# A change to a kernel

A Trainium2 kernel in Tile. Each change is traced through the code before it is run; then its result is given, and at the end why.

## The inputs

From the reference program:

~~~python
D_MODEL = 2048
BATCH = 1
SEQ = 256
DEPTH = 1
CHUNK = 64
Q_BLOCK = 128
CONV_WIDTH = D_MODEL // 2
ATTN_WIDTH = D_MODEL - CONV_WIDTH
CONV_KERNEL = 31
N_HEADS = 8
V_HEAD_DIM = ATTN_WIDTH // N_HEADS
QK_HEAD_DIM = V_HEAD_DIM // 2
D_FF = 5632
N_MOD = 9
IN_WIDTH = 2 * CONV_WIDTH + 3 * ATTN_WIDTH
EPS = 1e-6
NEG_INF = -1e30
kernel_name = 'hybrid_conformer_diffattn_macaron_block'
_drawn_inputs = setup_inputs
def setup_inputs(seed: int = 0) -> dict:
    key = jax.random.key(seed)
    ks = jax.random.split(key, 26)
    f32 = jnp.float32
    D, L = D_MODEL, DEPTH
    def nrm(k, shape, std):
        return jax.random.normal(k, shape, f32) * std
    return {
        'x': nrm(ks[0], (BATCH, SEQ, D), 1.0),
        'c': nrm(ks[1], (BATCH, D), 1.0),
        'w_ada': nrm(ks[2], (L, D, N_MOD * D), 0.5 * D ** -0.5),
        'b_ada': nrm(ks[3], (L, N_MOD * D), 0.01),
        'g_pre': 1.0 + nrm(ks[4], (L, 3, D), 0.02),
        'g_post': 1.0 + nrm(ks[5], (L, 3, D), 0.02),
        'w_ffn1_gate': nrm(ks[6], (L, D, D_FF), D ** -0.5),
        'w_ffn1_up': nrm(ks[7], (L, D, D_FF), D ** -0.5),
        'w_ffn1_down': nrm(ks[8], (L, D_FF, D), D_FF ** -0.5),
        'w_in': nrm(ks[9], (L, D, IN_WIDTH), D ** -0.5),
        'b_in_conv': nrm(ks[10], (L, 2 * CONV_WIDTH), 0.02),
        'w_dw': nrm(ks[11], (L, CONV_KERNEL, CONV_WIDTH), CONV_KERNEL ** -0.5),
        'b_dw': nrm(ks[12], (L, CONV_WIDTH), 0.02),
        'conv_ln_g': 1.0 + nrm(ks[13], (L, CONV_WIDTH), 0.02),
        'conv_ln_b': nrm(ks[14], (L, CONV_WIDTH), 0.02),
        'lam_q1': nrm(ks[15], (L, QK_HEAD_DIM), 0.1),
        'lam_k1': nrm(ks[16], (L, QK_HEAD_DIM), 0.1),
        'lam_q2': nrm(ks[17], (L, QK_HEAD_DIM), 0.1),
        'lam_k2': nrm(ks[18], (L, QK_HEAD_DIM), 0.1),
        'subln_g': 1.0 + nrm(ks[19], (L, V_HEAD_DIM), 0.02),
        'w_out': nrm(ks[20], (L, CONV_WIDTH + ATTN_WIDTH, D), (CONV_WIDTH + ATTN_WIDTH) ** -0.5),
        'w_ffn2_gate': nrm(ks[21], (L, D, D_FF), D ** -0.5),
        'w_ffn2_up': nrm(ks[22], (L, D, D_FF), D ** -0.5),
        'w_ffn2_down': nrm(ks[23], (L, D_FF, D), D_FF ** -0.5),
    }
def setup_inputs(seed=0):
    import zlib
    import numpy as np
    out = dict(_drawn_inputs(seed))
    spreads = {}
    factors = {'b_ada': 3.969,
     'g_pre': 6.218,
     'g_post': 7.78,
     'b_in_conv': 22.445,
     'b_dw': 8.0,
     'conv_ln_g': 36.788,
     'conv_ln_b': 37.711,
     'lam_q1': 4.996,
     'lam_k1': 6.773,
     'lam_q2': 5.318,
     'lam_k2': 8.0,
     'subln_g': 34.344}
    for name, (base, spread) in spreads.items():
        noise = np.random.default_rng([zlib.crc32(name.encode()), seed]).standard_normal(out[name].shape)
        drawn = base * np.exp(spread * noise) if base else spread * noise
        out[name] = __import__('jax').numpy.asarray(drawn.astype(out[name].dtype))
    for name, factor in factors.items():
        out[name] = (out[name] * factor).astype(out[name].dtype)
    return out
~~~

## The kernel

This version passes the check below.

~~~python
import math
from contextlib import ExitStack
import concourse.bass as bass
import concourse.tile as tile
from concourse import mybir
from concourse.masks import make_identity
from concourse._compat import with_exitstack
F32 = mybir.dt.float32
F32R = mybir.dt.float32r
AF = mybir.ActivationFunctionType
ALU = mybir.AluOpType
AX = mybir.AxisListType
PSUM = bass.MemoryType.PSUM
P = 128
D = 2048
S = 256
NT = S // P
NK = D // P
DFF = 5632
NFF = DFF // P
CW = 1024
NC_ = CW // P
KW = 31
NH = 8
DH = 64
EPS = 1e-6
NEG = -1e30
LAM_INIT = 0.8 - 0.6 * math.exp(-0.3 * 0)
SCALE = DH ** -0.5
NMOD = 9
C_C = 0
C_BADA = C_C + NK
C_GPRE = C_BADA + NMOD * NK
C_GPOST = C_GPRE + 3 * NK
C_BIN = C_GPOST + 3 * NK
C_WDW = C_BIN + 2 * NC_
C_BDW = C_WDW + NC_ * KW
C_LNG = C_BDW + NC_
C_LNB = C_LNG + NC_
C_SUB = C_LNB + NC_
C_END = C_SUB + 1
FF_GROUPS = [(0, 12), (12, 24), (24, 36), (36, 44)]
NF = (7, 2, 2)
EVERY1 = 1.4
TAPS = 3
@with_exitstack
def block_kernel(ctx: ExitStack, tc: tile.TileContext, x, cols, lamv, wada,
                 wk1, wg1, wu1, wd1, wkc, wqk, wv, wo, wk2, wg2, wu2, wd2, out):
    nc = tc.nc
    pool = lambda name, bufs, **k: ctx.enter_context(tc.tile_pool(name=name, bufs=bufs, **k))
    cp = pool("const", 1)
    rawp = pool("raw", 5)
    hip = pool("hi", 5)
    lop = pool("lo", 5)
    bp = pool("big", 36)
    tp = pool("tmp", 6)
    sp = pool("small", 4)
    vpp = pool("vpad", 8)
    ps = pool("ps", 8, space=PSUM)
    n_name = [0]
    def nm(s):
        n_name[0] += 1
        return f"{s}_{n_name[0]}"
    def bank():
        return ps.tile([P, 512], F32, tag="ps", name=nm("ps"))
    def big(dt=F32):
        return bp.tile([P, 512], dt, tag="big", name=nm("big"))
    def tmp(dt=F32):
        return tp.tile([P, 512], dt, tag="tmp", name=nm("tmp"))
    def small(n, tag):
        return sp.tile([P, n], F32, tag=tag, name=nm(tag))
    par = cp.tile([P, C_END], F32, tag="par", name="par")
    nc.sync.dma_start(par, cols)
    xt = [cp.tile([P, D], F32, tag=f"x{t}", name=f"x{t}") for t in range(NT)]
    for u in range(2):
        for t in range(NT):
            cs = slice(u * 1024, (u + 1) * 1024)
            nc.sync.dma_start(xt[t][:, cs], x[t * P:(t + 1) * P, cs])
    ident = cp.tile([P, P], F32, tag="ident", name="ident")
    make_identity(nc, ident)
    zero = cp.tile([P, 512], F32R, tag="zero", name="zero")
    nc.vector.memset(zero.bitcast(F32), 0.0)
    csil = cp.tile([P, NK], F32, tag="csil", name="csil")
    nc.scalar.activation(csil, par[:, C_C:C_C + NK], AF.Silu)
    crow = cp.tile([P, D], F32, tag="crow", name="crow")
    gs = cp.tile([P, 3 * NK], F32, tag="gs", name="gs")
    sh = cp.tile([P, 3 * NK], F32, tag="sh", name="sh")
    gt = cp.tile([P, 3 * NK], F32, tag="gt", name="gt")
    def rows_of(col4):
        b = bank()
        for j in range(4):
            nc.tensor.transpose(b[:, j * P:(j + 1) * P], col4[:, j:j + 1].broadcast_to([P, P]), ident)
        return b
    for u in range(4):
        nc.vector.tensor_copy(crow[:, u * 512:(u + 1) * 512], rows_of(csil[:, u * 4:(u + 1) * 4]))
    fill = []
    n_fill = [0]
    def load(src, w=2048):
        raw = rawp.tile([P, 2048], F32, tag="raw", name=nm("raw"))
        nc.sync.dma_start(raw[:, :w], src)
        return raw
    def split(raw, half, w=1024):
        r = raw[:, half * w:(half + 1) * w]
        hi = hip.tile([P, 1024], F32R, tag="hi", name=nm("hi"))
        nc.scalar.copy(hi[:, :w], r)
        lo = lop.tile([P, 1024], F32R, tag="lo", name=nm("lo"))
        ins = nc.vector.tensor_tensor(out=lo[:, :w], in0=r, in1=hi[:, :w].bitcast(F32), op=ALU.subtract)
        if fill:
            with tc.issue_after(ins.ins):
                for f in fill[:n_fill[0]]:
                    f()
            del fill[:n_fill[0]]
        return hi, lo
    def split_act(v, w=512):
        hi = big(F32R)
        nc.scalar.copy(hi[:, :w], v[:, :w])
        lo = big(F32R)
        nc.vector.tensor_tensor(out=lo[:, :w], in0=v[:, :w], in1=hi[:, :w].bitcast(F32),
                                op=ALU.subtract)
        return hi, lo
    def ada_chunk(m, kt):
        raw = load(wada[m * NK + kt])
        acc = small(1, "acc")
        nc.vector.scalar_tensor_tensor(out=raw, in0=raw, scalar=1.0, in1=crow, op0=ALU.mult, op1=ALU.mult,
                                       accum_out=acc)
        l, kind = divmod(m, 3)
        c0 = l * NK + kt
        bias = par[:, C_BADA + m * NK + kt:C_BADA + m * NK + kt + 1]
        if kind == 0:
            nc.vector.tensor_tensor(out=sh[:, c0:c0 + 1], in0=acc, in1=bias, op=ALU.add)
        else:
            dst, g = (gs, C_GPRE) if kind == 1 else (gt, C_GPOST)
            if kind == 1:
                nc.vector.tensor_scalar(out=acc, in0=acc, scalar1=1.0, scalar2=None, op0=ALU.add)
            nc.vector.scalar_tensor_tensor(out=dst[:, c0:c0 + 1], in0=acc, scalar=bias,
                                           in1=par[:, g + c0:g + c0 + 1], op0=ALU.add, op1=ALU.mult)
    def ada_list(ms):
        for m in ms:
            for kt in range(NK):
                ada_chunk(m, kt)
                yield
    def rsqrt_of(ss, n, width, mul):
        red = small(width, f"rs{width}")
        nc.vector.reduce_sum(red, ss, axis=AX.X)
        return rsqrt_tail(red, n, width, mul)
    def rsqrt_tail(red, n, width, mul):
        k = 1.0 / (mul * mul)
        nc.vector.tensor_scalar(out=red, in0=red, scalar1=k / n, scalar2=k * EPS,
                                op0=ALU.mult, op1=ALU.add)
        sq = small(width, f"sq{width}")
        nc.scalar.activation(sq, red, AF.Sqrt)
        r = small(width, f"ri{width}")
        nc.vector.reciprocal(r, sq)
        return r
    def pre_norm(l, xn, h, kt):
        b = bank()
        for t in range(NT):
            src = xn[t][kt // 4]
            o = (kt % 4) * P
            nc.tensor.transpose(b[:, t * P:(t + 1) * P], src[:, o:o + P], ident)
        v = tmp()
        c = l * NK + kt
        nc.vector.tensor_scalar(out=v[:, :S], in0=b[:, :S], scalar1=gs[:, c:c + 1], scalar2=sh[:, c:c + 1],
                                op0=ALU.mult, op1=ALU.add)
        if kt % 2 == 0:
            h.append((big(F32R), big(F32R)))
        hi, lo = h[-1]
        cs = slice((kt % 2) * S, (kt % 2 + 1) * S)
        nc.scalar.copy(hi[:, cs], v[:, :S])
        nc.vector.tensor_tensor(out=lo[:, cs], in0=v[:, :S], in1=hi[:, cs].bitcast(F32), op=ALU.subtract)
    def scaled(src, r):
        xn = []
        for t in range(NT):
            row = []
            for u in range(4):
                b = big()
                nc.vector.tensor_scalar(out=b, in0=src[t][:, u * 512:(u + 1) * 512],
                                        scalar1=r[:, t:t + 1], scalar2=None, op0=ALU.mult)
                row.append(b)
            xn.append(row)
        return xn
    def sums_of_x():
        ss = small(NT * 4, "ssx").rearrange("p (t u) -> p t u", u=4)
        for t in range(NT):
            for u in range(4):
                j = tmp()
                nc.scalar.activation(j, xt[t][:, u * 512:(u + 1) * 512], AF.Square,
                                     accum_out=ss[:, t, u:u + 1])
        return ss
    def mm3(o, a, b, first, last):
        (ah, al), (bh, bl) = a, b
        nc.tensor.matmul(o, ah, bh, start=first, stop=False)
        nc.tensor.matmul(o, ah, bl, start=False, stop=False)
        nc.tensor.matmul(o, al, bh, start=False, stop=last)
    def s_tiles(srcs, h):
        raws = [load(s) for s in srcs]
        banks = [bank() for _ in srcs]
        for half in range(2):
            parts = [split(r, half) for r in raws]
            for k8 in range(8):
                kt = half * 8 + k8
                hh, hl = h[kt // 2]
                cs = slice((kt % 2) * S, (kt % 2 + 1) * S)
                for (wh, wl), b in zip(parts, banks):
                    ws = slice(k8 * P, (k8 + 1) * P)
                    mm3(b[:, :S], (wh[:, ws], wl[:, ws]), (hh[:, cs], hl[:, cs]), kt == 0, kt == NK - 1)
        return banks
    class Front:
        def __init__(self, w, h, n):
            self.w, self.h, self.n = w, h, n
            self.per = 2048 // (2 * n * P)
            self.banks = [bank() for _ in range(n)]
            for b in self.banks:
                nc.tensor.matmul(b, zero[:, :P], zero, start=True, stop=False)
        def step(self, kt):
            n, per = self.n, self.per
            if kt % per == 0:
                self.raw = load(self.w[kt // per], per * 2 * n * P)
            hh, hl = self.h[kt // 2]
            cs = slice((kt % 2) * S, (kt % 2 + 1) * S)
            w = max(n * P, 1024) if per > 1 else n * P
            for half in range(2):
                o = (kt % per) * 2 * n * P + half * n * P
                if o % w == 0:
                    self.wh, self.wl = split(self.raw, o // w, w)
                for j in range(n):
                    ws = slice(o % w + j * P, o % w + (j + 1) * P)
                    b = self.banks[j][:, half * S:(half + 1) * S]
                    nc.tensor.matmul(b, self.wh[:, ws], hh[:, cs], start=False, stop=False)
                    nc.tensor.matmul(b, self.wh[:, ws], hl[:, cs], start=False, stop=False)
                    nc.tensor.matmul(b, self.wl[:, ws], hh[:, cs], start=False,
                                     stop=half == 1 and kt == NK - 1)
        def tiles(self, j):
            b = self.banks[j]
            return b[:, :S], b[:, S:]
    def m_unit(srcs, acts):
        banks = [bank() for _ in range(NT)]
        n = len(acts)
        for ci, s in enumerate(srcs):
            raw = load(s)
            for half in range(2):
                wh, wl = split(raw, half)
                for j in range(2):
                    k = ci * 4 + half * 2 + j
                    ah, al, o = acts[k]
                    ws = slice(j * 512, (j + 1) * 512)
                    for t in range(NT):
                        cs = slice(o + t * P, o + (t + 1) * P)
                        mm3(banks[t], (ah[:, cs], al[:, cs]), (wh[:, ws], wl[:, ws]), k == 0, k == n - 1)
        return banks
    def m_evac(g, n_g, u, banks, y, l, ss):
        for t in range(NT):
            if g == 0:
                y[t][u] = big()
                nc.scalar.copy(y[t][u], banks[t])
            else:
                nc.vector.tensor_tensor(out=y[t][u], in0=banks[t], in1=y[t][u], op=ALU.add)
            if g == n_g - 1:
                j = tmp()
                nc.scalar.activation(j, y[t][u], AF.Square, accum_out=ss[:, t, u:u + 1])
        if g == n_g - 1:
            gb = rows_of(gt[:, l * NK + 4 * u:l * NK + 4 * (u + 1)])
            for t in range(NT):
                nc.vector.tensor_tensor(out=y[t][u], in0=y[t][u], in1=gb, op=ALU.mult)
    def residual(y, ss, mul, final=False):
        ry = rsqrt_of(ss, D, NT, mul)
        ssx = small(NT * 4, "ssx").rearrange("p (t u) -> p t u", u=4)
        for u in range(4):
            for t in range(NT):
                xs = xt[t][:, u * 512:(u + 1) * 512]
                o = tmp() if final else xs
                nc.vector.scalar_tensor_tensor(out=o, in0=y[t][u], scalar=ry[:, t:t + 1], in1=xs,
                                               op0=ALU.mult, op1=ALU.add)
                if final:
                    nc.sync.dma_start(out[t * P:(t + 1) * P, u * 512:(u + 1) * 512], o)
                else:
                    j = tmp()
                    nc.scalar.activation(j, xs, AF.Square, accum_out=ssx[:, t, u:u + 1])
        return ssx
    def ffn(l, h, front, wg, wu, wd, bg, every):
        y = [[None] * 4 for _ in range(NT)]
        ss = small(NT * 4, "ssy").rearrange("p (t u) -> p t u", u=4)
        n = 0
        for gi, (f0, f1) in enumerate(FF_GROUPS):
            acts = []
            for f in range(f0, f1):
                if f % 2 == 0:
                    mh, ml = big(F32R), big(F32R)
                if f < NF[l]:
                    bgt, bup = front.tiles(f)
                else:
                    bgt = s_tiles([wg[f]], h)[0]
                    bup = s_tiles([wu[f]], h)[0]
                    n += 2
                o = (f % 2) * S
                sg = tmp()
                nc.scalar.activation(sg[:, :S], bgt[:, :S], AF.Silu)
                v = tmp()
                nc.vector.tensor_tensor(out=v[:, :S], in0=bup[:, :S], in1=sg[:, :S], op=ALU.mult)
                nc.scalar.copy(mh[:, o:o + S], v[:, :S])
                nc.vector.tensor_tensor(out=ml[:, o:o + S], in0=v[:, :S], in1=mh[:, o:o + S].bitcast(F32),
                                        op=ALU.subtract)
                acts.append((mh, ml, o))
                while bg is not None and n >= every:
                    n -= every
                    next(bg, None)
            for u in range(4):
                banks = m_unit([wd[c, u] for c in range(f0 // 4, f1 // 4)], acts)
                m_evac(gi, len(FF_GROUPS), u, banks, y, l, ss)
                n += (f1 - f0) // 4
                while bg is not None and n >= every:
                    n -= every
                    next(bg, None)
        return y, ss
    def ffn_phase(l, xn, wk, wg, wu, wd, bg, every):
        h = []
        if l:
            for kt in range(NK):
                pre_norm(l, xn, h, kt)
        front = Front(wk, h, NF[l])
        for kt in range(NK):
            if not l:
                ada_chunk(1, kt)
                ada_chunk(0, kt)
                pre_norm(l, xn, h, kt)
            front.step(kt)
        return ffn(l, h, front, wg, wu, wd, bg, every)
    rx = rsqrt_of(sums_of_x(), D, NT, 1.0)
    bg = ada_list((2, 3, 4, 6, 7, 5))
    y, ss = ffn_phase(0, scaled(xt, rx), wk1, wg1, wu1, wd1, bg, EVERY1)
    ssx = residual(y, ss, 0.5)
    lv = cp.tile([P, 4, DH], F32, tag="lv", name="lv")
    nc.sync.dma_start(lv.rearrange("p a b -> p (a b)"), lamv.partition_broadcast(P))
    onesc = cp.tile([P, P], F32, tag="onesc", name="onesc")
    nc.gpsimd.memset(onesc, 1.0 / CW)
    dist = cp.tile([P, 3 * P], F32, tag="dist", name="dist")
    nc.gpsimd.iota(dist[:, 0:P], pattern=[[-1, P]], base=0, channel_multiplier=1,
                   allow_small_or_imprecise_dtypes=True)
    nc.gpsimd.iota(dist[:, P:3 * P], pattern=[[-1, 2 * P]], base=P, channel_multiplier=1,
                   allow_small_or_imprecise_dtypes=True)
    nc.scalar.activation(dist, dist, AF.Abs)
    nlam = cp.tile([P, 1], F32, tag="nlam", name="nlam")
    lprod = cp.tile([P, 2, DH], F32, tag="lprod", name="lprod")
    lred = cp.tile([P, 2], F32, tag="lred", name="lred")
    nc.vector.tensor_tensor(out=lprod, in0=lv[:, 0::2, :], in1=lv[:, 1::2, :], op=ALU.mult)
    nc.vector.reduce_sum(lred, lprod, axis=AX.X)
    nc.scalar.activation(lred, lred, AF.Exp)
    nc.vector.tensor_tensor(out=nlam, in0=lred[:, 1:2], in1=lred[:, 0:1], op=ALU.subtract)
    nc.vector.tensor_scalar(out=nlam, in0=nlam, scalar1=-LAM_INIT, scalar2=None, op0=ALU.add)
    rx = rsqrt_of(ssx, D, NT, 1.0)
    xn = scaled(xt, rx)
    h = []
    for kt in range(NK):
        pre_norm(1, xn, h, kt)
    front = Front(wkc, h, NF[1])
    for kt in range(NK):
        front.step(kt)
    co = [big() for _ in range(NC_ // 2)]
    cot = lambda c: co[c // 2][:, (c % 2) * S:(c % 2 + 1) * S]
    vps = []
    def tap(c, j):
        w = par[:, C_WDW + c * KW + j:C_WDW + c * KW + j + 1]
        if j == 0:
            nc.vector.tensor_scalar(out=cot(c), in0=vps[c][:, 0:S], scalar1=w,
                                    scalar2=par[:, C_BDW + c:C_BDW + c + 1], op0=ALU.mult, op1=ALU.add)
        else:
            nc.vector.scalar_tensor_tensor(out=cot(c), in0=vps[c][:, j:j + S], scalar=w, in1=cot(c),
                                           op0=ALU.mult, op1=ALU.add)
    n_fill[0] = TAPS
    for c in range(NC_):
        if c < NF[1]:
            ba, bgg = front.tiles(c)
        else:
            ba = s_tiles([wqk[c - NF[1]]], h)[0]
            bgg = s_tiles([wqk[NC_ - 2 * NF[1] + c]], h)[0]
        sg = tmp()
        nc.scalar.activation(sg[:, :S], bgg[:, :S], AF.Sigmoid,
                             bias=par[:, C_BIN + NC_ + c:C_BIN + NC_ + c + 1])
        vp = vpp.tile([P, S + KW - 1], F32, tag="vp", name=nm("vp"))
        nc.gpsimd.memset(vp[:, 0:KW - 1], 0.0)
        nc.vector.scalar_tensor_tensor(out=vp[:, KW - 1:], in0=ba[:, :S],
                                       scalar=par[:, C_BIN + c:C_BIN + c + 1], in1=sg[:, :S],
                                       op0=ALU.add, op1=ALU.mult)
        vps.append(vp)
        if c % 2:
            fill += [lambda c=c_, j=j: tap(c, j) for j in range(KW) for c_ in (c - 1, c)]
    aTs = []
    qk = {}
    for hd in range(NH):
        next(bg, None)
        next(bg, None)
        if hd % 2 == 0:
            q2, k2 = big(), big()
        o = (hd % 2) * S
        bq = s_tiles([wqk[2 * (NC_ - NF[1]) + hd]], h)[0]
        nc.scalar.copy(q2[:, o:o + S], bq[:, :S])
        bk = s_tiles([wqk[2 * (NC_ - NF[1]) + NH + hd]], h)[0]
        nc.scalar.copy(k2[:, o:o + S], bk[:, :S])
        slope = 2.0 ** (-8.0 * (hd + 1.0) / NH)
        bT = None
        aT = big()
        a_s = []
        for qt in range(NT):
            nk = P * (qt + 1)
            dd = dist[:, 0:P] if qt == 0 else dist[:, P:3 * P]
            p = tmp().rearrange("p (m k) -> p m k", m=2)
            for m in range(2):
                b = bank()
                pr = slice(m * DH, (m + 1) * DH)
                nc.tensor.matmul(b[:, :nk], q2[pr, o + qt * P:o + (qt + 1) * P], k2[pr, o:o + nk],
                                 start=True, stop=True)
                nc.vector.scalar_tensor_tensor(out=p[:, m, :nk], in0=dd, scalar=-slope / SCALE,
                                               in1=b[:, :nk], op0=ALU.mult, op1=ALU.add)
            nc.gpsimd.memset(p[0:64, :, nk - 64:nk], NEG)
            mx = small(2, "mx")
            nc.vector.reduce_max(mx, p[:, :, :nk], axis=AX.X)
            nc.vector.tensor_scalar(out=mx, in0=mx, scalar1=-SCALE, scalar2=None, op0=ALU.mult)
            sm = small(2, "sm")
            for m in range(2):
                nc.scalar.activation(p[:, m, :nk], p[:, m, :nk], AF.Exp, bias=mx[:, m:m + 1],
                                     scale=SCALE, accum_out=sm[:, m:m + 1])
            nc.vector.reciprocal(sm, sm)
            nc.vector.tensor_scalar(out=p[:, 1, :nk], in0=p[:, 1, :nk], scalar1=sm[:, 1:2],
                                    scalar2=nlam, op0=ALU.mult, op1=ALU.mult)
            nc.vector.scalar_tensor_tensor(out=p[:, 0, :nk], in0=p[:, 0, :nk], scalar=sm[:, 0:1],
                                           in1=p[:, 1, :nk], op0=ALU.mult, op1=ALU.add)
            a_s.append(p)
        bT = bank()
        for n, (qt, kt) in enumerate(((0, 0), (1, 0), (1, 1))):
            nc.tensor.transpose(bT[:, n * P:(n + 1) * P], a_s[qt][:, 0, kt * P:(kt + 1) * P], ident)
        nc.scalar.copy(aT[:, :3 * P], bT[:, :3 * P])
        aTs.append(aT)
    v = [[None] * 2 for _ in range(NT)]
    hacts = [(h[kt // 2][0], h[kt // 2][1], (kt % 2) * S) for kt in range(NK)]
    for u in range(2):
        banks = m_unit([wv[kq, u] for kq in range(4)], hacts)
        for t in range(NT):
            v[t][u] = big()
            nc.scalar.copy(v[t][u], banks[t])
    y = [[None] * 4 for _ in range(NT)]
    ss = small(NT * 4, "ssy").rearrange("p (t u) -> p t u", u=4)
    acts = []
    for hp in range(NH // 2):
        bo = bank()
        for j in range(2):
            hd = 2 * hp + j
            vs = lambda t: v[t][hd // 4][:, (hd % 4) * P:(hd % 4 + 1) * P]
            nc.tensor.matmul(bo[:, j * S:j * S + P], aTs[hd][:, 0:P], vs(0), start=True, stop=True)
            nc.tensor.matmul(bo[:, j * S + P:(j + 1) * S], aTs[hd][:, P:2 * P], vs(0), start=True, stop=False)
            nc.tensor.matmul(bo[:, j * S + P:(j + 1) * S], aTs[hd][:, 2 * P:3 * P], vs(1), start=False, stop=True)
        o = tmp()
        nc.scalar.activation(o, bo, AF.Square)
        red = small(4, "rs4")
        nc.vector.reduce_sum(red, o.rearrange("p (a b) -> p a b", b=P), axis=AX.X)
        r = rsqrt_tail(red, P, 4, 1.0)
        on = tmp()
        nc.vector.tensor_tensor(out=on.rearrange("p (a b) -> p a b", b=P),
                                in0=bo.rearrange("p (a b) -> p a b", b=P),
                                in1=r.rearrange("p (a b) -> p a b", b=1).broadcast_to([P, 4, P]), op=ALU.mult)
        b2 = bank()
        for n in range(4):
            nc.tensor.transpose(b2[:, n * P:(n + 1) * P], on[:, n * P:(n + 1) * P], ident)
        ya = tmp()
        nc.vector.tensor_scalar(out=ya, in0=b2, scalar1=par[:, C_SUB:C_SUB + 1], scalar2=1.0 - LAM_INIT,
                                op0=ALU.mult, op1=ALU.mult)
        yh, yl = split_act(ya)
        acts += [(yh, yl, 0), (yh, yl, S)]
    for u in range(4):
        banks = m_unit([wo[2 + kq, u] for kq in range(2)], acts)
        m_evac(0, 2, u, banks, y, 1, ss)
    for _ in bg:
        pass
    for f in fill:
        f()
    fill.clear()
    def channel_mean(tiles):
        acc = tmp()
        nc.vector.tensor_tensor(out=acc, in0=tiles[0], in1=tiles[1], op=ALU.add)
        for i in range(2, len(tiles)):
            nc.vector.tensor_tensor(out=acc, in0=acc, in1=tiles[i], op=ALU.add)
        b = bank()
        nc.tensor.matmul(b[:, :S], onesc, acc[:, 0:S], start=True, stop=False)
        nc.tensor.matmul(b[:, :S], onesc, acc[:, S:2 * S], start=False, stop=True)
        return b
    mu = channel_mean(co)
    var_acc = tmp()
    for i, t_ in enumerate(co):
        for j in range(2):
            nc.vector.tensor_tensor(out=t_[:, j * S:(j + 1) * S], in0=t_[:, j * S:(j + 1) * S],
                                    in1=mu[:, :S], op=ALU.subtract)
        if i == 0:
            nc.scalar.activation(var_acc, t_, AF.Square)
        else:
            q = tmp()
            nc.scalar.activation(q, t_, AF.Square)
            nc.vector.tensor_tensor(out=var_acc, in0=var_acc, in1=q, op=ALU.add)
    vb = bank()
    nc.tensor.matmul(vb[:, :S], onesc, var_acc[:, 0:S], start=True, stop=False)
    nc.tensor.matmul(vb[:, :S], onesc, var_acc[:, S:2 * S], start=False, stop=True)
    rln = tmp()
    nc.vector.tensor_scalar(out=rln[:, :S], in0=vb[:, :S], scalar1=EPS, scalar2=None, op0=ALU.add)
    nc.scalar.activation(rln[:, S:2 * S], rln[:, :S], AF.Sqrt)
    nc.vector.reciprocal(rln[:, :S], rln[:, S:2 * S])
    acts = []
    for i, t_ in enumerate(co):
        for j in range(2):
            c = 2 * i + j
            v = t_[:, j * S:(j + 1) * S]
            nc.vector.scalar_tensor_tensor(out=v, in0=v, scalar=par[:, C_LNG + c:C_LNG + c + 1],
                                           in1=rln[:, :S], op0=ALU.mult, op1=ALU.mult)
            nc.scalar.activation(v, v, AF.Silu, bias=par[:, C_LNB + c:C_LNB + c + 1])
        yh, yl = split_act(t_)
        acts += [(yh, yl, 0), (yh, yl, S)]
    for u in range(4):
        banks = m_unit([wo[kq, u] for kq in range(2)], acts)
        m_evac(1, 2, u, banks, y, 1, ss)
    ssx = residual(y, ss, 1.0)
    rx = rsqrt_of(ssx, D, NT, 1.0)
    y, ss = ffn_phase(2, scaled(xt, rx), wk2, wg2, wu2, wd2, ada_list((8,)), 6)
    residual(y, ss, 0.5, final=True)
def _layout(i):
    import numpy as np
    c = np.ascontiguousarray
    col = lambda a: a.reshape(-1, P).T
    w_ada = i["w_ada"][0]
    b_ada = i["b_ada"][0]
    wdw = i["w_dw"][0].reshape(KW, NC_, P).transpose(2, 1, 0).reshape(P, NC_ * KW)
    cols = np.concatenate(
        [col(i["c"][0]), col(b_ada), col(i["g_pre"][0]), col(i["g_post"][0]), col(i["b_in_conv"][0]), wdw,
         col(i["b_dw"][0]), col(i["conv_ln_g"][0]), col(i["conv_ln_b"][0]), col(i["subln_g"][0])], axis=1)
    lamv = np.concatenate([i["lam_q1"][0], i["lam_k1"][0], i["lam_q2"][0], i["lam_k2"][0]])
    s_blocks = lambda w: c(w.reshape(NK, P, -1, P).transpose(2, 1, 0, 3)).reshape(-1, P, 2048)
    m_blocks = lambda w: c(w.reshape(-1, 4, P, w.shape[1] // 512, 512).transpose(0, 3, 2, 1, 4)).reshape(
        -1, w.shape[1] // 512, P, 2048)
    def front(a, b, n):
        per = 2048 // (2 * n * P)
        w = np.concatenate([a[:, :n * P], b[:, :n * P]], axis=1)
        return c(w.reshape(NK // per, per, P, 2 * n * P).transpose(0, 2, 1, 3)).reshape(NK // per, P, -1)
    w_in = i["w_in"][0]
    return {
        "x": c(i["x"][0]),
        "cols": c(cols),
        "lamv": c(lamv),
        "wada": c(w_ada.T).reshape(NMOD * NK, P, D),
        "wk1": front(i["w_ffn1_gate"][0], i["w_ffn1_up"][0], NF[0]),
        "wg1": s_blocks(i["w_ffn1_gate"][0]),
        "wu1": s_blocks(i["w_ffn1_up"][0]),
        "wd1": m_blocks(i["w_ffn1_down"][0]),
        "wkc": front(w_in[:, :CW], w_in[:, CW:2 * CW], NF[1]),
        "wqk": s_blocks(np.concatenate([w_in[:, NF[1] * P:CW], w_in[:, CW + NF[1] * P:4 * CW]], axis=1)),
        "wv": m_blocks(w_in[:, 4 * CW:]),
        "wo": m_blocks(i["w_out"][0]),
        "wk2": front(i["w_ffn2_gate"][0], i["w_ffn2_up"][0], NF[2]),
        "wg2": s_blocks(i["w_ffn2_gate"][0]),
        "wu2": s_blocks(i["w_ffn2_up"][0]),
        "wd2": m_blocks(i["w_ffn2_down"][0]),
    }
def kernel(**inputs):
    import numpy as np
    import concourse.bacc as bacc
    from concourse.bass_utils import run_bass_kernel_spmd
    nc = bacc.Bacc("TRN2", target_bir_lowering=False, num_devices=1)
    arrays, args = {}, []
    for name, a in _layout({k: np.asarray(v) for k, v in inputs.items()}).items():
        arrays[f"in_{name}"] = a
        args.append(nc.dram_tensor(f"in_{name}", a.shape, mybir.dt.from_np(a.dtype), kind="ExternalInput").ap())
    args.append(nc.dram_tensor("out_0", (S, D), F32, kind="ExternalOutput").ap())
    with tile.TileContext(nc) as tc:
        block_kernel(tc, *args)
    r = run_bass_kernel_spmd(nc, [arrays], core_ids=[0])
    return r.results[0]["out_0"].reshape(1, S, D)
~~~

## The check

Each version is built for the chip and then run in the instruction-level simulator with its race detector on. The run must end, and the outputs must be finite and agree with the reference within bounds. A version can fail by a data race, a semaphore race, a deadlock, NaN or inf, wrong values, a read of memory that it has not written, or a refusal by the build. The simulator fills memory that was never written with NaN and refuses most reads of bytes that still belong to an earlier tile. Tile gives a tile its slot at its first write; tiles of one tag take their slots in the order in which the code first writes them, while other ready work may be reordered; a deadlock over slots is found when the kernel is built.

## Change 1, to the kernel above

~~~diff
--- before.py
+++ after.py
@@ -187,11 +187,15 @@
                 nc.scalar.activation(j, xt[t][:, u * 512:(u + 1) * 512], AF.Square,
                                      accum_out=ss[:, t, u:u + 1])
         return ss
+    last_mm = [None]
     def mm3(o, a, b, first, last):
         (ah, al), (bh, bl) = a, b
         nc.tensor.matmul(o, ah, bh, start=first, stop=False)
         nc.tensor.matmul(o, ah, bl, start=False, stop=False)
-        nc.tensor.matmul(o, al, bh, start=False, stop=last)
+        last_mm[0] = nc.tensor.matmul(o, al, bh, start=False, stop=last)
+    def behind(f, *a):
+        with tc.issue_after(last_mm[0].ins):
+            f(*a)
     def s_tiles(srcs, h):
         raws = [load(s) for s in srcs]
         banks = [bank() for _ in srcs]
@@ -233,10 +237,12 @@
         def tiles(self, j):
             b = self.banks[j]
             return b[:, :S], b[:, S:]
-    def m_unit(srcs, acts):
+    def m_unit(srcs, acts, hooks={}):
         banks = [bank() for _ in range(NT)]
-        n = len(acts)
+        n = 4 * len(srcs)
         for ci, s in enumerate(srcs):
+            if ci in hooks:
+                hooks[ci]()
             raw = load(s)
             for half in range(2):
                 wh, wl = split(raw, half)
@@ -384,92 +390,125 @@
         vps.append(vp)
         if c % 2:
             fill += [lambda c=c_, j=j: tap(c, j) for j in range(KW) for c_ in (c - 1, c)]
-    aTs = []
-    qk = {}
+    w_q, w_k = wqk[2 * (NC_ - NF[1]):], wqk[2 * (NC_ - NF[1]) + NH:]
+    qk, prob, aTs = {}, {}, {}
+    den = cp.tile([P, NH * NT], F32, tag="den", name="den")
+    def project(w, hd, i):
+        if (hd // 2, i) not in qk:
+            qk[hd // 2, i] = big()
+        o = (hd % 2) * S
+        nc.scalar.copy(qk[hd // 2, i][:, o:o + S], s_tiles([w[hd]], h)[0][:, :S])
+    def softmax(hd):
+        q2, k2 = qk[hd // 2, 0], qk[hd // 2, 1]
+        o = (hd % 2) * S
+        slope = 2.0 ** (-8.0 * (hd + 1.0) / NH)
+        qts = ((0, 0, P), (1, P, 3 * P))
+        p = []
+        for m in range(2):
+            pr = slice(m * DH, (m + 1) * DH)
+            b = bank()
+            for qt, c0, c1 in qts:
+                nc.tensor.matmul(b[:, c0:c1], q2[pr, o + qt * P:o + (qt + 1) * P], k2[pr, o:o + c1 - c0],
+                                 start=True, stop=True)
+            pm = big()
+            nc.vector.scalar_tensor_tensor(out=pm[:, :3 * P], in0=dist, scalar=-slope / SCALE,
+                                           in1=b[:, :3 * P], op0=ALU.mult, op1=ALU.add)
+            for qt, c0, c1 in qts:
+                nc.gpsimd.memset(pm[0:64, c1 - 64:c1], NEG)
+            p.append(pm)
+        mx = small(4, "mx")
+        for m in range(2):
+            for qt, c0, c1 in qts:
+                nc.vector.reduce_max(mx[:, 2 * qt + m:2 * qt + m + 1], p[m][:, c0:c1], axis=AX.X)
+        nc.vector.tensor_scalar(out=mx, in0=mx, scalar1=-SCALE, scalar2=None, op0=ALU.mult)
+        d0 = den[:, hd * NT:(hd + 1) * NT]
+        d1 = small(2, "sm")
+        for m, d in ((0, d0), (1, d1)):
+            for qt, c0, c1 in qts:
+                nc.scalar.activation(p[m][:, c0:c1], p[m][:, c0:c1], AF.Exp,
+                                     bias=mx[:, 2 * qt + m:2 * qt + m + 1], scale=SCALE,
+                                     accum_out=d[:, qt:qt + 1])
+        f = small(2, "sf")
+        nc.vector.reciprocal(f, d1)
+        nc.vector.scalar_tensor_tensor(out=f, in0=f, scalar=nlam, in1=d0, op0=ALU.mult, op1=ALU.mult)
+        for qt, c0, c1 in qts:
+            nc.vector.scalar_tensor_tensor(out=p[0][:, c0:c1], in0=p[1][:, c0:c1], scalar=f[:, qt:qt + 1],
+                                           in1=p[0][:, c0:c1], op0=ALU.mult, op1=ALU.add)
+        prob[hd] = p
+    def flip(hd):
+        b = bank()
+        for n in range(3):
+            nc.tensor.transpose(b[:, n * P:(n + 1) * P], prob[hd][0][:, n * P:(n + 1) * P], ident)
+        aTs[hd] = prob[hd][1]
+        nc.scalar.copy(aTs[hd][:, :3 * P], b[:, :3 * P])
+    v = {}
+    heads = {}
+    acts = []
+    def values(u, hooks):
+        hacts = [(h[kt // 2][0], h[kt // 2][1], (kt % 2) * S) for kt in range(NK)]
+        banks = m_unit([wv[kq, u] for kq in range(4)], hacts, hooks)
+        for t in range(NT):
+            v[t, u] = big()
+            nc.scalar.copy(v[t, u], banks[t])
+    def mix_values(u):
+        bs = []
+        sq = small(8, "rs8")
+        for hp in (0, 1):
+            bo = bank()
+            for j in range(2):
+                e = 2 * hp + j
+                a = aTs[4 * u + e]
+                vs = lambda t: v[t, u][:, e * P:(e + 1) * P]
+                nc.tensor.matmul(bo[:, j * S:j * S + P], a[:, 0:P], vs(0), start=True, stop=True)
+                nc.tensor.matmul(bo[:, j * S + P:(j + 1) * S], a[:, P:2 * P], vs(0), start=True, stop=False)
+                nc.tensor.matmul(bo[:, j * S + P:(j + 1) * S], a[:, 2 * P:3 * P], vs(1), start=False, stop=True)
+            o = tmp()
+            nc.scalar.activation(o, bo, AF.Square)
+            nc.vector.reduce_sum(sq[:, 4 * hp:4 * hp + 4], o.rearrange("p (a b) -> p a b", b=P), axis=AX.X)
+            bs.append(bo)
+        rd = small(8, "rd8")
+        nc.vector.reciprocal(rd, den[:, 8 * u:8 * (u + 1)])
+        nc.vector.tensor_tensor(out=sq, in0=sq, in1=rd, op=ALU.mult)
+        nc.vector.tensor_tensor(out=sq, in0=sq, in1=rd, op=ALU.mult)
+        r = rsqrt_tail(sq, P, 8, 1.0)
+        nc.vector.tensor_tensor(out=r, in0=r, in1=rd, op=ALU.mult)
+        for hp in (0, 1):
+            on = tmp()
+            nc.vector.tensor_tensor(
+                out=on.rearrange("p (a b) -> p a b", b=P), in0=bs[hp].rearrange("p (a b) -> p a b", b=P),
+                in1=r[:, 4 * hp:4 * hp + 4].rearrange("p (a b) -> p a b", b=1).broadcast_to([P, 4, P]),
+                op=ALU.mult)
+            heads[u, hp] = on
+    def head_acts(u):
+        for hp in (0, 1):
+            b = bank()
+            for n in range(4):
+                nc.tensor.transpose(b[:, n * P:(n + 1) * P], heads[u, hp][:, n * P:(n + 1) * P], ident)
+            ya = tmp()
+            nc.vector.tensor_scalar(out=ya, in0=b, scalar1=par[:, C_SUB:C_SUB + 1], scalar2=1.0 - LAM_INIT,
+                                    op0=ALU.mult, op1=ALU.mult)
+            yh, yl = split_act(ya)
+            acts.extend([(yh, yl, 0), (yh, yl, S)])
     for hd in range(NH):
         next(bg, None)
         next(bg, None)
-        if hd % 2 == 0:
-            q2, k2 = big(), big()
-        o = (hd % 2) * S
-        bq = s_tiles([wqk[2 * (NC_ - NF[1]) + hd]], h)[0]
-        nc.scalar.copy(q2[:, o:o + S], bq[:, :S])
-        bk = s_tiles([wqk[2 * (NC_ - NF[1]) + NH + hd]], h)[0]
-        nc.scalar.copy(k2[:, o:o + S], bk[:, :S])
-        slope = 2.0 ** (-8.0 * (hd + 1.0) / NH)
-        bT = None
-        aT = big()
-        a_s = []
-        for qt in range(NT):
-            nk = P * (qt + 1)
-            dd = dist[:, 0:P] if qt == 0 else dist[:, P:3 * P]
-            p = tmp().rearrange("p (m k) -> p m k", m=2)
-            for m in range(2):
-                b = bank()
-                pr = slice(m * DH, (m + 1) * DH)
-                nc.tensor.matmul(b[:, :nk], q2[pr, o + qt * P:o + (qt + 1) * P], k2[pr, o:o + nk],
-                                 start=True, stop=True)
-                nc.vector.scalar_tensor_tensor(out=p[:, m, :nk], in0=dd, scalar=-slope / SCALE,
-                                               in1=b[:, :nk], op0=ALU.mult, op1=ALU.add)
-            nc.gpsimd.memset(p[0:64, :, nk - 64:nk], NEG)
-            mx = small(2, "mx")
-            nc.vector.reduce_max(mx, p[:, :, :nk], axis=AX.X)
-            nc.vector.tensor_scalar(out=mx, in0=mx, scalar1=-SCALE, scalar2=None, op0=ALU.mult)
-            sm = small(2, "sm")
-            for m in range(2):
-                nc.scalar.activation(p[:, m, :nk], p[:, m, :nk], AF.Exp, bias=mx[:, m:m + 1],
-                                     scale=SCALE, accum_out=sm[:, m:m + 1])
-            nc.vector.reciprocal(sm, sm)
-            nc.vector.tensor_scalar(out=p[:, 1, :nk], in0=p[:, 1, :nk], scalar1=sm[:, 1:2],
-                                    scalar2=nlam, op0=ALU.mult, op1=ALU.mult)
-            nc.vector.scalar_tensor_tensor(out=p[:, 0, :nk], in0=p[:, 0, :nk], scalar=sm[:, 0:1],
-                                           in1=p[:, 1, :nk], op0=ALU.mult, op1=ALU.add)
-            a_s.append(p)
-        bT = bank()
-        for n, (qt, kt) in enumerate(((0, 0), (1, 0), (1, 1))):
-            nc.tensor.transpose(bT[:, n * P:(n + 1) * P], a_s[qt][:, 0, kt * P:(kt + 1) * P], ident)
-        nc.scalar.copy(aT[:, :3 * P], bT[:, :3 * P])
-        aTs.append(aT)
-    v = [[None] * 2 for _ in range(NT)]
-    hacts = [(h[kt // 2][0], h[kt // 2][1], (kt % 2) * S) for kt in range(NK)]
-    for u in range(2):
-        banks = m_unit([wv[kq, u] for kq in range(4)], hacts)
-        for t in range(NT):
-            v[t][u] = big()
-            nc.scalar.copy(v[t][u], banks[t])
+        project(w_q, hd, 0)
+        if hd >= 1:
+            behind(softmax, hd - 1)
+        if hd >= 2:
+            behind(flip, hd - 2)
+        project(w_k, hd, 1)
+    for _ in bg:
+        pass
+    values(0, {1: lambda: behind(softmax, NH - 1), 2: lambda: behind(flip, NH - 2)})
+    values(1, {0: lambda: behind(flip, NH - 1), 2: lambda: behind(mix_values, 0)})
+    behind(mix_values, 1)
+    behind(head_acts, 0)
     y = [[None] * 4 for _ in range(NT)]
     ss = small(NT * 4, "ssy").rearrange("p (t u) -> p t u", u=4)
-    acts = []
-    for hp in range(NH // 2):
-        bo = bank()
-        for j in range(2):
-            hd = 2 * hp + j
-            vs = lambda t: v[t][hd // 4][:, (hd % 4) * P:(hd % 4 + 1) * P]
-            nc.tensor.matmul(bo[:, j * S:j * S + P], aTs[hd][:, 0:P], vs(0), start=True, stop=True)
-            nc.tensor.matmul(bo[:, j * S + P:(j + 1) * S], aTs[hd][:, P:2 * P], vs(0), start=True, stop=False)
-            nc.tensor.matmul(bo[:, j * S + P:(j + 1) * S], aTs[hd][:, 2 * P:3 * P], vs(1), start=False, stop=True)
-        o = tmp()
-        nc.scalar.activation(o, bo, AF.Square)
-        red = small(4, "rs4")
-        nc.vector.reduce_sum(red, o.rearrange("p (a b) -> p a b", b=P), axis=AX.X)
-        r = rsqrt_tail(red, P, 4, 1.0)
-        on = tmp()
-        nc.vector.tensor_tensor(out=on.rearrange("p (a b) -> p a b", b=P),
-                                in0=bo.rearrange("p (a b) -> p a b", b=P),
-                                in1=r.rearrange("p (a b) -> p a b", b=1).broadcast_to([P, 4, P]), op=ALU.mult)
-        b2 = bank()
-        for n in range(4):
-            nc.tensor.transpose(b2[:, n * P:(n + 1) * P], on[:, n * P:(n + 1) * P], ident)
-        ya = tmp()
-        nc.vector.tensor_scalar(out=ya, in0=b2, scalar1=par[:, C_SUB:C_SUB + 1], scalar2=1.0 - LAM_INIT,
-                                op0=ALU.mult, op1=ALU.mult)
-        yh, yl = split_act(ya)
-        acts += [(yh, yl, 0), (yh, yl, S)]
     for u in range(4):
-        banks = m_unit([wo[2 + kq, u] for kq in range(2)], acts)
+        banks = m_unit([wo[2 + kq, u] for kq in range(2)], acts, {1: lambda: behind(head_acts, 1)} if u == 0 else {})
         m_evac(0, 2, u, banks, y, 1, ss)
-    for _ in bg:
-        pass
     for f in fill:
         f()
     fill.clear()
~~~

### Trace

1. The diff, hunk by hunk.
- `mm3` stores its third matmul in `last_mm[0]`. New `behind` runs a function under `tc.issue_after(last_mm[0].ins)`. No memory is touched.
- `m_unit` gains `hooks`, called before `load(s)`, and takes `n = 4 * len(srcs)` in place of `len(acts)`.
- The head loop is replaced. `project` fills `qk` tiles in tag `big`. `softmax` uses two banks, two `big` tiles, small tags `mx` (now 4 wide), `sm`, `sf`, and the new const tile `den`. `flip` uses one bank and writes into `prob[hd][1]`.
- The value section becomes `values`, `mix_values` (tags `rs8`, `rd8`, `sq8`, `ri8`, two banks, `tmp`) and `head_acts` (one bank at a time, `tmp`, four `big`).
- `for _ in bg` moves ahead of `values(0, ...)`. The first output unit gets a hook at `ci == 1`.

2. `n = 4 * len(srcs)`. FFN groups: 12 acts with 3 sources gives 12, and 8 acts with 2 gives 8. Values: 4 sources gives 16, and `hacts` has 16. Output: 2 sources gives 8. `start` and `stop` therefore stay at k = 0 and at the true last k.
For u = 0 the list has 4 entries at the call. `acts[k]` for k = 0..3 uses those. At `ci == 1` the hook runs `head_acts(1)`, whose `acts.extend` changes the same list object before k = 4. Units 1 to 3 see 8 entries. The reassignment `acts = []` comes only in the convolution part, after the last call of `head_acts`; `v = t_[...]` is likewise after the last `mix_values`.

3. Is everything written before it is read, in trace order? hd = 0: `project(w_q, 0, 0)`, `project(w_k, 0, 1)`. hd = 1: q of 1, then `softmax(0)`, which reads columns 0..255 of both `qk` tiles, written at hd = 0; then k of 1. hd = 2: q of 2, `softmax(1)`, `flip(0)`, k of 2. hd = 7: q of 7, `softmax(6)`, `flip(5)`, k of 7. `values(0)`: `softmax(7)` at ci = 1 and `flip(6)` at ci = 2. `values(1)`: `flip(7)` at ci = 0 and `mix_values(0)` at ci = 2, which needs `aTs` 0..3 and `v[t, 0]`, both done. `mix_values(1)` needs `aTs` 4..7 and `v[t, 1]`, also done. Then comes `head_acts(0)`.
The weight indices are `wqk[12 + hd]` and `wqk[20 + hd]`, as before.

4. Score layout. `qts` is (0, 0, 128) and (1, 128, 384). Key slices have length 128 and 256. `dist` columns 0..127 hold |p - j| and 128..383 hold |128 + p - j|, so one 384-column operation matches both. The mask memsets hit columns 64..127 and 320..383 of rows 0..63; the second is old columns 192..255 shifted by 128. Columns 384..511 of `pm` are never written; are they read? `flip` stops at `3 * P`, the exponentials at c1 = 384, and `mix_values` reads up to `3 * P`. No.

5. PSUM bits. The two matmuls into one score bank both have `start=True` at disjoint columns. The Trainium skill on PSUM says this flag clears bits over the bank, not data. Neither group adds later, so nothing is lost. Both use the same 64 input partitions; the other m goes to another bank, so different row tiles do not share one.
In `mix_values` the bank gets: j = 0 columns 0..127; then 128..255 start and add; then j = 1 the same. The j = 1 start would spoil the j = 0 sum only if it went ahead of the add. Accesses of one bank tensor keep queue order on TensorE, and j = 0 is complete by then.

6. Arithmetic. `p[0]` and `p[1]` are unnormalised exponentials with sums d0 and d1. `f` = (1/d1) * nlam * d0, with nlam = -lambda. The combination is p0 + p1 * f = d0 * (p0/d0 - lambda * p1/d1). Each output row is thus d0 times the true one. `sq` is the sum of squares times d0²; two products with `rd` restore it, `rsqrt_tail` applies 1/128 and EPS, and `r * rd` divides the scaled row by d0. EPS keeps its place.
Index check: `den` column for head 4u + e and tile t is 8u + 2e + t. `sq` column is 4hp + 2j + t, and e = 2hp + j gives 2e + t. They agree. The row maximum gives exp(0) = 1, so every sum is at least about 1 and no reciprocal blows up; the unmasked keys keep the maximum finite.
`mx` column 2qt + m is written by all four reductions before the scaling, and the exponential bias reads the same column.

7. In-place reuse of `prob[hd][1]`. Its last read is the combining `scalar_tensor_tensor`; `flip` transposes `prob[hd][0]`, the result of that instruction, and the copy then overwrites 384 columns. Tile tracks that write after read. The transpose order n = 0, 1, 2 is (0,0), (1,0), (1,1), matching `a[:, 0:P]`, `a[:, P:2 * P]`, `a[:, 2 * P:3 * P]`.

8. Slots of `big` (36). h holds 16, `co` 4. At hd = 6 after `softmax(5)`: qk 3, `prob[0..5][1]` 6, first tiles of 4 and 5 make 2, total 31. In `values(0)` at `softmax(7)`: 16 + 4 + qk 2 + 8 + 2 = 32. At its end: 16 + 4 + 8 + 1 + 2 = 31. Late in `values(1)`: `aTs` 0..3 are done, so 16 + 4 + 4 + 4 = 28. In the output phase: 4 + acts 8 + y 8 plus leftovers of at most 8. The peak stays below 36, so each first write waits only on earlier instructions.

9. Slots of `tmp` (6). After `mix_values(0)` two `on` tiles stay. `mix_values(1)` peaks at 2 + 2 = 4 (its `o` tiles are read before the `on` tiles). `head_acts(0)` adds one `ya`, giving 5. No unit in between takes `tmp` while they wait, since `m_evac` with g = 0 of 2 does not. Banks: 2 for a unit plus 2 for `softmax` or `mix_values` plus 1 for `flip`, below 8. Small tags each hold one or two of 4.

10. Could `issue_after` close a cycle? The edge goes to an instruction already traced. `softmax` and `flip` need only copies and exponentials traced earlier. Nothing called inside `behind` calls `split`, so the tap block is not nested. `last_mm[0]` is set by earlier `s_tiles` before the first `behind` at hd = 1.

11. Space is tight, so in bytes per partition. Const: 2180 + 16384 + 512 + 2048 + 64 + 8192 + 576 + 1024 + 512 + 1536 + 4 + 512 + 8 + 64 = 33616. raw 40960, hi and lo 40960, big 73728, tmp 12288, vpad 9152: running total 210704. Small: 13 tags, each at most 32 bytes, times 4 = 1664, giving 212368. Rounding to 32 bytes adds 28 + 28 + 24 + 64 = 144, giving 212512. The Trainium skill on SBUF gives 224 - 16 = 208 KiB, 212992. Only a few hundred bytes remain; the growth is 320 (two more tags and `den`).

12. The early drain of `bg`. Chunks for m = 5 write `gt` for l = 1, read first in `m_evac(1, 2, ...)`, later still. Raw slots are released by their own reads.

13. Operand legality. The memset on the Pool engine writes SBUF only. Each `scalar_tensor_tensor` has at most one PSUM input, and its scalars are `[P, 1]` fp32. `r[:, 4 * hp:4 * hp + 4]` is broadcast as before, with one PSUM input.

14. Weighing: no fault found. The riskiest new access is the reading of `acts[4..7]` inside the first output unit, closed by the hook call ahead of `raw = load(s)` at ci = 1. The remaining doubt is the thin SBUF margin of step 11. The forecast is a run that ends with matching values.

Verdict before the run: it passes the check (chance of passing: 87 in 100).

### Result

The version passed the check.

## Why change 1 passed

A near version failed with a data race:

~~~text
PsumBankConflict: PSUM bank conflict (core 0): PE WRITE(ps_1454_9536) and the earlier PE WRITE(ps_1454_9536) both use PSUM bank 7, partitions 0-31, and nothing orders them: the earlier instruction is PE instruction #6298 and engine PE is only synchronized with PE instructions through #6249. PSUM collision: two Tensor Engine matmuls from different row tiles (stationary operands at SBUF partitions 0 and 64, tiling mode 64x128) write the same PSUM bank quadrant (partitions 0-127 and 0-127) without ordering. The PE array runs different row tiles of one tiling mode concurrently; on trn2 this is NRT error 1004 (PSUM_COLLISION) at 4 or more fp32 columns per matmul and silently wrong sums at 1-2 col [cut]
~~~

From that version to this one:

~~~diff
--- before.py
+++ after.py
@@ -403,36 +403,42 @@
         o = (hd % 2) * S
         slope = 2.0 ** (-8.0 * (hd + 1.0) / NH)
-        for qt in range(NT):
-            nk = P * (qt + 1)
-            dd = dist[:, 0:P] if qt == 0 else dist[:, P:3 * P]
+        qts = ((0, 0, P), (1, P, 3 * P))
+        p = []
+        for m in range(2):
+            pr = slice(m * DH, (m + 1) * DH)
             b = bank()
-            for m in range(2):
-                pr = slice(m * DH, (m + 1) * DH)
-                nc.tensor.matmul(b[:, m * nk:(m + 1) * nk], q2[pr, o + qt * P:o + (qt + 1) * P],
-                                 k2[pr, o:o + nk], start=True, stop=True)
-            p = big()[:, :2 * nk].rearrange("p (m k) -> p m k", m=2)
-            nc.vector.scalar_tensor_tensor(
-                out=p, in0=dd.rearrange("p (m k) -> p m k", m=1).broadcast_to([P, 2, nk]),
-                scalar=-slope / SCALE, in1=b[:, :2 * nk].rearrange("p (m k) -> p m k", m=2),
-                op0=ALU.mult, op1=ALU.add)
-            nc.gpsimd.memset(p[0:64, :, nk - 64:nk], NEG)
-            mx = small(2, "mx")
-            nc.vector.reduce_max(mx, p, axis=AX.X)
-            nc.vector.tensor_scalar(out=mx, in0=mx, scalar1=-SCALE, scalar2=None, op0=ALU.mult)
-            d0 = den[:, hd * NT + qt:hd * NT + qt + 1]
-            d1 = small(1, "sm")
-            nc.scalar.activation(p[:, 0], p[:, 0], AF.Exp, bias=mx[:, 0:1], scale=SCALE, accum_out=d0)
-            nc.scalar.activation(p[:, 1], p[:, 1], AF.Exp, bias=mx[:, 1:2], scale=SCALE, accum_out=d1)
-            f = small(1, "sf")
-            nc.vector.reciprocal(f, d1)
-            nc.vector.tensor_scalar(out=f, in0=f, scalar1=nlam, scalar2=d0, op0=ALU.mult, op1=ALU.mult)
-            nc.vector.scalar_tensor_tensor(out=p[:, 0], in0=p[:, 1], scalar=f, in1=p[:, 0],
-                                           op0=ALU.mult, op1=ALU.add)
-            prob[hd, qt] = p
+            for qt, c0, c1 in qts:
+                nc.tensor.matmul(b[:, c0:c1], q2[pr, o + qt * P:o + (qt + 1) * P], k2[pr, o:o + c1 - c0],
+                                 start=True, stop=True)
+            pm = big()
+            nc.vector.scalar_tensor_tensor(out=pm[:, :3 * P], in0=dist, scalar=-slope / SCALE,
+                                           in1=b[:, :3 * P], op0=ALU.mult, op1=ALU.add)
+            for qt, c0, c1 in qts:
+                nc.gpsimd.memset(pm[0:64, c1 - 64:c1], NEG)
+            p.append(pm)
+        mx = small(4, "mx")
+        for m in range(2):
+            for qt, c0, c1 in qts:
+                nc.vector.reduce_max(mx[:, 2 * qt + m:2 * qt + m + 1], p[m][:, c0:c1], axis=AX.X)
+        nc.vector.tensor_scalar(out=mx, in0=mx, scalar1=-SCALE, scalar2=None, op0=ALU.mult)
+        d0 = den[:, hd * NT:(hd + 1) * NT]
+        d1 = small(2, "sm")
+        for m, d in ((0, d0), (1, d1)):
+            for qt, c0, c1 in qts:
+                nc.scalar.activation(p[m][:, c0:c1], p[m][:, c0:c1], AF.Exp,
+                                     bias=mx[:, 2 * qt + m:2 * qt + m + 1], scale=SCALE,
+                                     accum_out=d[:, qt:qt + 1])
+        f = small(2, "sf")
+        nc.vector.reciprocal(f, d1)
+        nc.vector.scalar_tensor_tensor(out=f, in0=f, scalar=nlam, in1=d0, op0=ALU.mult, op1=ALU.mult)
+        for qt, c0, c1 in qts:
+            nc.vector.scalar_tensor_tensor(out=p[0][:, c0:c1], in0=p[1][:, c0:c1], scalar=f[:, qt:qt + 1],
+                                           in1=p[0][:, c0:c1], op0=ALU.mult, op1=ALU.add)
+        prob[hd] = p
     def flip(hd):
         b = bank()
-        for n, (qt, kt) in enumerate(((0, 0), (1, 0), (1, 1))):
-            nc.tensor.transpose(b[:, n * P:(n + 1) * P], prob[hd, qt][:, 0, kt * P:(kt + 1) * P], ident)
-        aTs[hd] = big()
+        for n in range(3):
+            nc.tensor.transpose(b[:, n * P:(n + 1) * P], prob[hd][0][:, n * P:(n + 1) * P], ident)
+        aTs[hd] = prob[hd][1]
         nc.scalar.copy(aTs[hd][:, :3 * P], b[:, :3 * P])
     v = {}
~~~

The easiest place to break is in `softmax`, where a head's two maps sit on `pr = slice(m * DH, (m + 1) * DH)`: SBUF partitions 0 to 63 for m = 0 and 64 to 127 for m = 1. These are two row tiles, which the PE array may run at once. Here `b = bank()` stands inside `for m in range(2)`, so one bank receives both query tiles of a single m. Both of its matmuls have the same row tile; the other row tile writes another bank.

The near version called `b = bank()` once per `qt` and wrote `b[:, m * nk:(m + 1) * nk]` for both m. Its message names that case: stationary operands at partitions 0 and 64, one tile `ps_1454_9536`, bank 7, nothing ordering them. Disjoint columns did not help. The rule is in the message and in the Trainium skill on PSUM: different row tiles of one tiling mode may not write one bank × quadrant together. Tile gives two TensorE instructions that follow each other on one bank of one tile queue order only.

The kernel before the change was protected by `b = bank()` inside its m loop. The regrouping also keeps the mask, `dist` and `den` columns consistent. The simulator's pass does not settle the chip; no chip was run.

The trace in hindsight. The forecast was right. Step 5 decided it: "Both use the same 64 input partitions; the other m goes to another bank" is exactly what the near version lacked. Step 14 nevertheless ranked the `acts[4..7]` read as riskiest, not this bank.

Step 8 is false in "16 + 4 + 4 + 4 = 28": once `aTs` 0..3 and `v[t, 0]` are released, the count is at most 16 + 4 + 4 + 2 = 26. Just before the release it is at most 30; the peak of 32 stands.

Step 10 is false in "need only copies and exponentials traced earlier": `flip` reads the result of the VectorE `scalar_tensor_tensor`, also traced earlier, so no cycle follows.

Step 13 is false in "its scalars are `[P, 1]` fp32": the one that adds `dist` takes the immediate `-slope / SCALE`, as it did before the change, which is equally legal.

The pass settles the build doubts: the thin SBUF margin of step 11, the slots, and the `issue_after` edges.

To carry over. When score matmuls whose operands start at SBUF partitions 0 and 64 are regrouped into fewer PSUM tiles, check that each bank receives only one of the two row tiles unless a wait or an explicit drain orders them, since disjoint columns do not separate them.
